# A change to a kernel

A Trainium2 kernel in raw Bass. Each change is traced through the code before it is run; then its result is given, and at the end why.

## The inputs

From the reference program:

~~~python
D_MODEL = 2048
BATCH = 1
SEQ = 256
DEPTH = 1
GRID_W = 64
NA_HEADS = 8
NA_HEAD_DIM = 128
NA_WIDTH = NA_HEADS * NA_HEAD_DIM
NA_MAX_ROWS = 8
NA_COLS = 16
S5_GROUP = 16
S5_GROUPS = 64
S5_WIDTH = S5_GROUP * S5_GROUPS
S5_STATE = 64
D_FF = 256 * (-(-8 * D_MODEL // (3 * 256)))
IN_COLS = 3 * NA_WIDTH + S5_WIDTH + 2 * D_MODEL
LN_EPS = 1e-5
DEEPNORM_ALPHA = (2.0 * DEPTH) ** 0.25
DEEPNORM_BETA = (8.0 * DEPTH) ** -0.25
kernel_name = "hybrid_natten_s5_gated_deepnorm"
_drawn_inputs = setup_inputs
def setup_inputs(seed: int = 0) -> dict:
    key = jax.random.key(seed)
    ks = jax.random.split(key, 32)
    f32 = jnp.float32
    L = DEPTH
    nrm = lambda k, shape, sc: jax.random.normal(k, shape, f32) * sc
    n = jnp.arange(S5_STATE, dtype=f32)
    return {
        "x": nrm(ks[0], (BATCH, SEQ, D_MODEL), 1.0),
        "w_in": nrm(ks[1], (L, D_MODEL, IN_COLS), D_MODEL ** -0.5),
        "b_gate": nrm(ks[2], (L, 2 * D_MODEL), 0.02),
        "na_rpb": nrm(ks[3], (L, NA_HEADS, 2 * NA_MAX_ROWS - 1, 2 * NA_COLS - 1), 0.1),
        "w_na_out": nrm(ks[4], (L, NA_WIDTH, D_MODEL), NA_WIDTH ** -0.5),
        "s5_a_re": -0.5 + nrm(ks[5], (L, 2, S5_GROUPS, S5_STATE), 0.01),
        "s5_a_im": math.pi * n + nrm(ks[6], (L, 2, S5_GROUPS, S5_STATE), 0.01),
        "s5_log_dt": jax.random.uniform(ks[7], (L, 2, S5_GROUPS), f32, math.log(1e-3), math.log(1e-1)),
        "s5_b_re": nrm(ks[8], (L, 2, S5_GROUPS, S5_STATE, S5_GROUP), (2 * S5_GROUP) ** -0.5),
        "s5_b_im": nrm(ks[9], (L, 2, S5_GROUPS, S5_STATE, S5_GROUP), (2 * S5_GROUP) ** -0.5),
        "s5_c_re": nrm(ks[10], (L, 2, S5_GROUPS, S5_GROUP, S5_STATE), (2 * S5_STATE) ** -0.5),
        "s5_c_im": nrm(ks[11], (L, 2, S5_GROUPS, S5_GROUP, S5_STATE), (2 * S5_STATE) ** -0.5),
        "s5_d": nrm(ks[12], (L, S5_GROUPS, S5_GROUP), 1.0),
        "w_glu": nrm(ks[13], (L, S5_WIDTH, S5_WIDTH), S5_WIDTH ** -0.5),
        "b_glu": nrm(ks[14], (L, S5_WIDTH), 0.02),
        "w_s5_out": nrm(ks[15], (L, S5_WIDTH, D_MODEL), S5_WIDTH ** -0.5),
        "w_out": nrm(ks[16], (L, D_MODEL, D_MODEL), DEEPNORM_BETA * D_MODEL ** -0.5),
        "ln1_g": 1.0 + nrm(ks[17], (L, D_MODEL), 0.02),
        "ln1_b": nrm(ks[18], (L, D_MODEL), 0.02),
        "w_ffn_gate": nrm(ks[19], (L, D_MODEL, D_FF), D_MODEL ** -0.5),
        "w_ffn_up": nrm(ks[20], (L, D_MODEL, D_FF), D_MODEL ** -0.5),
        "w_ffn_down": nrm(ks[21], (L, D_FF, D_MODEL), DEEPNORM_BETA * D_FF ** -0.5),
        "ln2_g": 1.0 + nrm(ks[22], (L, D_MODEL), 0.02),
        "ln2_b": nrm(ks[23], (L, D_MODEL), 0.02),
    }
def setup_inputs(seed=0):
    import zlib
    import numpy as np
    out = dict(_drawn_inputs(seed))
    spreads = {}
    factors = {'b_gate': 52.792,
     'na_rpb': 8.0,
     's5_a_re': 64.0,
     's5_a_im': 60.592,
     's5_log_dt': 62.0,
     's5_b_re': 64.0,
     's5_b_im': 64.0,
     's5_c_re': 64.0,
     's5_c_im': 64.0,
     'b_glu': 56.612,
     'ln1_g': 2.712,
     'ln1_b': 2.726,
     'ln2_g': 8.015,
     'ln2_b': 8.153}
    for name, (base, spread) in spreads.items():
        noise = np.random.default_rng([zlib.crc32(name.encode()), seed]).standard_normal(out[name].shape)
        drawn = base * np.exp(spread * noise) if base else spread * noise
        out[name] = __import__('jax').numpy.asarray(drawn.astype(out[name].dtype))
    for name, factor in factors.items():
        out[name] = (out[name] * factor).astype(out[name].dtype)
    return out
~~~

## The kernel

This version passes the check below. Parts that the changes do not touch are left out, as marked.

~~~python
from contextlib import ExitStack
import numpy as np
import concourse.bass as bass
from concourse import mybir
F32 = mybir.dt.float32
F32R = mybir.dt.float32r
I32 = mybir.dt.int32
ALU = mybir.AluOpType
ACT = mybir.ActivationFunctionType
AX = mybir.AxisListType
P = 128
T = 256
TT = T // P
D = 2048
KD = D // P
HEADS = 8
DH = 128
GRID_W = 64
ROWS = T // GRID_W
NA_ROWS = 8
WIN = 16
# ... lines 22 to 27 left out
DFF = 5632
KF = DFF // P
# ... lines 30 to 36 left out
HC = 1024
RAW = 4
SPL = 3
PER_F = 12
TILES = 8
Q = 4
NB = T // Q
# ... lines 44 to 46 left out
BAND, SHIFT = 160, 96
TOK = np.arange(T).reshape(ROWS, GRID_W).T.reshape(-1)
# ... lines 49 to 55 left out
H_WO = H_S5O + KD
H_FF = H_WO + 4 * (KD // 2)
H_DN = H_FF + 4 * KF
H_END = H_DN + 4 * (KF // 2)
# ... lines 60 to 62 left out
N_WO = N_S5O + KD
N_FF = N_WO + 8
N_DN = N_FF + 2 * KF
U_ORDER = [(0, 0), (1, 0), (2, 0), (0, 1), (1, 1), (2, 1)] + [(n, h) for n in range(3, KS) for h in range(2)]
FF_ORDER = [(0, 0), (1, 0), (2, 0), (3, 0), (0, 1), (1, 1), (2, 1), (3, 1), (4, 0), (4, 1), (5, 0), (5, 1)]
LN2_DVE, LN2_POOL = [0, 1, 2, 4, 5, 6], [3, 7]
LN2_BANKS = (0, 1, 2, 3, 6, 7)
U_EVAC = [i + LAG for i, (_, h) in enumerate(U_ORDER) if h == 1]
EXP_C = [1 / 2, 1 / 6, 1 / 24, 1 / 120, 1 / 720, 1 / 5040]
SIN_C = [-1 / 6, 1 / 120, -1 / 5040, 1 / 362880, -1 / 39916800, 1 / 6227020800]
COS_C = [-1 / 2, 1 / 24, -1 / 720, 1 / 40320, -1 / 3628800, 1 / 479001600]
# ... lines 74 to 79 stand in the diff
    with ctx:
        B0 = (nc.sbuf_base + 63) // 32 * 32
        def at(name, shape, dt, kb):
            return nc.alloc_sbuf_tensor_at(name, shape, dt, offset=B0 + int(kb * 1024))
        def sem(name):
            return ctx.enter_context(nc.semaphore(name))
        raw = at("raw", [P, RAW, HC], F32, 0)
        whi = at("whi", [P, SPL, HC], F32R, 16)
        wlo = at("wlo", [P, SPL, HC], F32R, 28)
        act16 = at("act16", [P, KD, 2, T], F32R, 40)
        ident = at("ident", [P, P], F32, 72)
        col = at("col", [P, 80], F32, 72.75)
        stats = at("stats", [P, TT, 4, 6], F32, 73.125)
        lnm = at("lnm", [P, TT, 8], F32, 73.375)
# ... lines 94 to 99 left out
        vout = at("vout", [P, TT, 512], F32, 122)
# ... lines 101 to 124 left out
        vcur = at("vcur", [P, 2, TT, DH], F32, 206.25)
        qk = at("qk", [P, 2, 2, T], F32, 208.25)
        bm = at("bm", [P, 2, TT, BAND], F32, 212.25)
        S = at("S", [P, TT, T + SHIFT], F32, 214.75)
        PT = at("PT", [P, TT, BAND], F32, 217.5)
        sm = at("sm", [P, 4, TT], F32, 220.25)
        act8b = at("act8b", [P, KS, 2, T], F32R, 130)
        mid = at("mid", [P, KF, 2, T], F32R, 74)
        hp = at("hp", [P, TT, D], F32, 162)
        lnrow = at("lnrow", [P, 2, D], F32, 178)
# ... lines 135 to 140 stand in the diff
        usum = at("usum", [P, 2, T], F32, 204)
        ps = [ctx.enter_context(nc.psum_tensor(f"bank{i}", [P, 512], F32)) for i in range(8)]
        VB, YB, AB, WB = 3, 5, 6, 7
        u_dram = nc.dram_tensor("u_dram", [P, KS, T], F32, kind="Internal").ap()
        lam_dram = nc.dram_tensor("lam_dram", [Q - 1, 2 * KS, 2, 4, 2 * NS], F32, kind="Internal").ap()
# ... lines 146 to 148 left out
        hi_ready, lo_ready, w_used = sem("hi_ready"), sem("lo_ready"), sem("w_used")
        uv_copied, loop_copied, res_added = sem("uv_copied"), sem("loop_copied"), sem("res_added")
# ... lines 151 to 182 left out
        stat_ready, sqrt_loaded, var_ready, sd_ready, ln_step, norm_ready = (
            sem(n) for n in ("stat_ready", "sqrt_loaded", "var_ready", "sd_ready", "ln_step", "norm_ready"))
        hT_odd, norm_second = sem("hT_odd"), sem("norm_second")
        hT_psum, hT_f32, hT_hi, hT_lo, h_step = (sem(n) for n in ("hT_psum", "hT_f32", "hT_hi", "hT_lo", "h_step"))
# ... lines 187 to 196 left out
        def bank_of(n):
            if n < N_V:
                return n
            if n < N_LOOP:
                return (0, 1, 2, 5)[n - N_V]
            if n < N_NA1:
                return n % 3
            if n < N_WO:
                return (0, 1, 2, 3, 4, 7)[(n - N_NA1) % 6]
            if n < N_FF:
                return (5, 6, 4, 7, 0, 1, 2, 3)[n - N_WO]
            if n < N_DN:
                return (n - N_FF) % 6
            return (6 + n - N_DN) % 8
        def bank_before(n):
            return next((o for o in range(n - 1, -1, -1) if bank_of(o) == bank_of(n)), None)
        def taken(n):
# ... lines 214 to 217 left out
            if n < N_WO:
                return x_summed, n - N_NA1 + 1
            if n < N_FF:
                return res_added, n - N_WO + 1
            if n < N_DN:
                return (g_silu, mid_ready)[(n - N_FF) % 2], (n - N_FF) // 2 + 1
            return res_added, 8 + n - N_DN + 1
        def in_blocks(v):
            return v.rearrange("p (j r b) -> p j r b", j=Q, r=ROWS)
        def from_tokens(v):
            return v.rearrange("p (b j r) -> p j r b", j=Q, r=ROWS)
        def in_tokens(v):
            return v.rearrange("p (b j r) -> p b j r", j=Q, r=ROWS)
        def from_blocks(v):
            return v.rearrange("p (j r b) -> p b j r", j=Q, r=ROWS)
        def loop_home(f, o):
            if o < 2:
                return qk[:, f % 2, o, :]
            return (ga if o < 4 else gs)[:, 2 * f + o % 2, :]
        @block.sync
        def _(sp):
            def load(m, c):
                if not (isinstance(m, int) and 12 * m + c < RAW):
# ... lines 241 to 254 left out
            def stage_bias(f):
                sp.dma_start(bm[:, f % 2, :, :], bias[f, :, :].rearrange("p (t n) -> p t n", t=TT)
# ... lines 257 to 275 left out
            sp.dma_start(col[:, :], cols).then_inc(col_landed, 16)
# ... lines 277 to 314 left out
            for c in range(H_NA1, H_S5O + KD):
                if c == H_S5O:
                    sp.wait_ge(ys_lo, 2)
                if c in (H_S5O, H_S5O + 2, H_S5O + 4, H_S5O + 6):
                    b = slice(256 * (c - H_S5O), 256 * (c - H_S5O) + 512)
                    sp.dma_start(hp[:, :, b], xtok[:, b].rearrange("(t p) n -> p t n", p=P)).then_inc(xtok_landed, 16)
                if c in (H_S5O + 8, H_S5O + 11):
                    n = (c - H_S5O - 8) // 3
                    sp.dma_start(lnrow[:, n, :], lnrows[n:n + 1, :].to_broadcast([P, D])).then_inc(ln1_landed, 16)
# ... lines 324 to 327 left out
            c0 = H_FF + 4
# ... lines 329 to 332 left out
            sp.dma_start(lnrow[:, 0, :], lnrows[2:3, :].to_broadcast([P, D])).then_inc(ln2_landed, 16)
            sp.dma_start(lnrow[:, 1, 1536:D], lnrows[3:4, 1536:D].to_broadcast([P, 512])).then_inc(ln2_landed, 16)
# ... lines 335 to 340 left out
            for n, i in enumerate(LN2_DVE):
                sp.wait_ge(ln2_dve, n + 1)
                t, b = i // 4, slice(i % 4 * 512, i % 4 * 512 + (256 if i == LN2_DVE[5] else 512))
                sp.dma_start(out[t * P:(t + 1) * P, b], hp[:, t, b]).then_inc(stored, 16)
            t, b = LN2_DVE[5] // 4, slice(LN2_DVE[5] % 4 * 512 + 256, LN2_DVE[5] % 4 * 512 + 512)
            sp.wait_ge(ln2_dve, 7)
            sp.dma_start(out[t * P:(t + 1) * P, b], hp[:, t, b]).then_inc(stored, 16)
# ... lines 348 to 350 left out
        def _(pool):
            pool.memset(ident[:, :], 0.0).then_inc(const_step, 1)
# ... lines 353 to 360 left out
            pool.memset(lnm[:, :, 7:8], 1.0).then_inc(ones_ready, 1)
# ... lines 362 to 423 left out
            pool.wait_ge(hT_psum, 8)
# ... lines 425 to 440 left out
        def _(act):
            def split_hi(m, c):
                act.wait_ge(raw_landed[c % RAW], 48 * m + 16 * (c // RAW + 1))
                if not (isinstance(m, int) and 12 * m + c < SPL):
                    act.wait_ge(w_used, 12 * m + (c - SPL + 1))
                act.activation(whi[:, c % SPL, :], raw[:, c % RAW, :], ACT.Copy).then_inc(hi_ready, 1)
# ... lines 447 to 450 left out
            def turn_sign(f):
                act.wait_ge(bs_staged, 16 * f + 16)
                act.activation(bs[:, 1, :, :], bs[:, 1, :, :], ACT.Copy, scale=-1.0).then_inc(bs_turned, 1)
            def keep_lam():
                act.wait_ge(lam_turned, 1)
                v = ps[WB][:, :].rearrange("p (a r n) -> p a r n", a=2, r=2)
                for r in range(2):
                    act.activation(lamT[:, :, :, r, :], v[:, :, r, :].rearrange("p a (g n) -> p a g n", g=2), ACT.Copy,
                                   scale=(1.0, -1.0)[r]).then_inc(lam_kept, 1)
# ... lines 460 to 470 left out
            def decay_row(f):
# ... lines 472 to 476 left out
                act.activation(rr[:, :, 1:NB], r4[:, TILES * f:TILES * f + TILES].rearrange("p (t o) -> p t o", o=1)
                               .to_broadcast([P, TILES, NB - 1]), ACT.Copy).then_inc(r_ready, 1)
            def mirror(f):
                h = NB // 2
                act.wait_ge(tab_ready, 2 * f + 2)
                act.activation(ef[:, 0, :, 0:h], ef[:, 0, :, NB - 1:h - 1:-1], ACT.Copy).then_inc(e_mirror, 1)
                act.activation(ef[:, 2, :, 0:h], ef[:, 2, :, NB - 1:h - 1:-1], ACT.Copy, scale=-1.0).then_inc(e_mirror, 1)
                act.wait_ge(e_mirror, 2 * f + 2)
                act.activation(ef[:, 1::2, :, :].rearrange("p e t n -> p e (t n)"),
                               ef[:, 2:3, :, :].rearrange("p e t n -> p e (t n)").to_broadcast([P, 2, TILES * NB]), ACT.Copy,
                               scale=-1.0).then_inc(e_ready, 1)
            def keep_lags(f):
# ... lines 489 to 491 left out
                act.activation(lags[:, :, :].rearrange("p m n -> p (m n)"), ps[WB][:, 0:224], ACT.Copy).then_inc(w_evac, 1)
# ... lines 493 to 496 left out
            def cross_in(t, c):
                act.wait_ge(w_used, c + 1)
                act.activation(in_blocks(u[:, t, :]), from_tokens(ps[bank_of(N_U + t)][:, T:2 * T]), ACT.Copy).then_inc(in_cross, 1)
            act.dma_start(scratch[:, 0:3, :], params).then_inc(par_landed, 16)
            for i in range(XP):
                act.wait_ge(x_landed[i], 16)
                act.activation(act16[:, 2 * i:2 * i + 2, 0, :], xraw[:, 2 * i:2 * i + 2, :], ACT.Copy).then_inc(x_hi, 1)
                if i < 2:
                    act.wait_ge(raw_landed[0] if i else half_landed, 16)
                    act.activation(whi[:, 0, 512 * i:512 * i + 512], raw[:, 0, 512 * i:512 * i + 512], ACT.Copy
                                   ).then_inc(hi_ready if i else half_hi, 1)
# ... lines 508 to 535 left out
            def softmax_norm(f):
                act.wait_ge(sum_inv, f + 1)
                for t in range(TT):
                    act.activation(S[:, t, 0:BAND], S[:, t, 0:BAND], ACT.Copy, scale=sm[:, 3, t:t + 1]).then_inc(p_ready, 1)
# ... lines 540 to 544 left out
            def pt_copy(f):
# ... lines 546 to 548 left out
                act.activation(PT[:, :, :], ps[AB][:, :].rearrange("p (t n) -> p t n", t=TT)[:, :, 0:BAND], ACT.Copy).then_inc(pt_ready, 1)
            def attn_hi(f):
                act.wait_ge(pv_done, f + 1)
                act.activation(act8a[:, f, 0, :], ps[AB][:, 0:T], ACT.Copy).then_inc(att_hi, 1)
            def loop_copy(f, o):
                act.wait_ge(w_used, PER_F * f + (H_LOOP + 2 * o + 2))
                if o < 2 and f >= 2:
                    act.wait_ge(sc_ready, f - 1)
                act.activation(loop_home(f, o), ps[bank_of(N_LOOP + o)][:, T:2 * T], ACT.Copy).then_inc(loop_cross, 1)
            for f in range(HEADS):
                for j in range(PER_F):
# ... lines 560 to 569 left out
                    if f == 0:
                        if j == 0:
                            mirror(0)
                        if j == 1:
                            act.wait_ge(w_used, H_V + 16)
                            act.wait_ge(v_stored[0], 16)
                            for t in range(TT):
                                act.activation(vout[:, t, :], ps[bank_of(N_V + 2 + t)][:, :], ACT.Copy).then_inc(uv_copied, 1)
# ... lines 578 to 602 left out
            def cross(n, used):
                act.wait_ge(w_used, used)
# ... lines 605 to 614 left out
                act.activation(xsum[:, k % 4, :], ps[bank_of(n)][:, T:2 * T], ACT.Copy).then_inc(x_cross, 1)
            act.wait_ge(col_landed, 16)
            for j in range(8):
# ... lines 618 to 628 left out
                if j in (2, 3):
                    b = j - 2
                    act.wait_ge(gelu_done, b + 1)
                    act.activation(act8b[:, 4 * b:4 * b + 4, 0, :], u[:, 4 * b:4 * b + 4, :], ACT.Copy).then_inc(ys_hi, 1)
# ... lines 633 to 636 left out
                if j >= 4:
                    for t in (2 * j - 8, 2 * j - 7):
                        g = ga[:, t, :]
                        act.activation(g, g, ACT.Sigmoid, bias=col[:, t:t + 1]).then_inc(ga_sig, 1)
# ... lines 641 to 646 left out
            def glu_split(t):
                act.wait_ge(glu_y, t + 1)
                act.activation(in_tokens(act8b[:, t, 0, :]), from_blocks(u[:, t, :]), ACT.Copy).then_inc(glu_hi, 1)
            def mix_split(t):
                act.wait_ge(mix_ready, t + 1)
                act.activation(act16[:, t, 0, :], ga[:, t, :], ACT.Copy).then_inc(mix_hi, 1)
            for j in range(8):
                split_hi(0, H_GLU + j)
                t = 8 + j
                act.activation(ga[:, t, :], ga[:, t, :], ACT.Sigmoid, bias=col[:, t:t + 1]).then_inc(ga_sig, 1)
# ... lines 657 to 662 left out
            for j in range(8):
# ... lines 664 to 670 left out
                if j == 3:
                    act.wait_ge(w_used, H_NA2)
# ... lines 673 to 675 left out
                for t in (2 * j, 2 * j + 1):
                    act.activation(gs[:, t, :], gs[:, t, :], ACT.Sigmoid, bias=col[:, 16 + t:17 + t]).then_inc(gs_sig, 1)
            for j in range(KD):
                split_hi(0, H_S5O + j)
# ... lines 680 to 682 left out
            for j in range(32):
                split_hi(0, H_WO + j)
                if j < LAG_P:
                    cross(N_WO - LAG_P + j, H_WO - LAG_P + j + 1)
                if j < LAG_P + 1:
                    mix_split(KD - LAG_P - 1 + j)
            def load_sqrt(e):
                if e > 0:
                    act.wait_ge(sqrt_loaded, e)
                act.activation(lnm[:, 0, 5:6], eps1[:, :], ACT.Sqrt).then_inc(sqrt_loaded, 1)
            def mid_split_hi(n, b):
                act.wait_ge(mid_ready, n + 1)
                act.activation(mid[:, bass.ds(n, 1), 0, :], ev2[:, b:b + 1, :], ACT.Copy).then_inc(mid_hi, 1)
            def cross_gate(m, i, b, c):
                act.wait_ge(w_used, 12 * m + (H_FF + c + 1))
                act.activation(gsum[:, b, :], ps[bank_of(N_FF + 2 * i)][:, T:2 * T], ACT.Copy).then_inc(g_cross, 1)
            def cross_up(n, i, b, used):
                act.wait_ge(w_used, used)
                if not isinstance(n, int) or n >= 2:
                    act.wait_ge(mid_ready, n - 1)
                act.activation(usum[:, b, :], ps[bank_of(N_FF + (2 * i + 1) % 6)][:, T:2 * T], ACT.Copy).then_inc(u_cross, 1)
            def gate(n, i, b):
                act.wait_ge(g_summed, n + 1)
                if not isinstance(n, int) or n >= 3:
                    act.wait_ge(mid_ready, n - 2)
                act.activation(ev[:, i, :], gsum[:, b, :], ACT.Silu).then_inc(g_silu, 1)
# ... lines 709 to 737 stand in the diff
                    cross_gate(0, 0, 0, 4)
                if c == 7:
                    gate(0, 0, 0)
                    cross_up(0, 0, 0, H_FF + 6)
                if c == 8:
                    mid_split_hi(0, 0)
                    cross_gate(0, 1, 1, 6)
                if c == 9:
                    gate(1, 1, 1)
                    cross_up(1, 1, 1, H_FF + 8)
# ... lines 748 to 751 left out
            def ff(m, p, count=3):
                for i in range(count):
                    for q in range(4):
                        split_hi(m, H_FF + 4 * i + q)
                        if q == 0:
                            gate(3 * m + i - 1, (i - 1) % 3, (p + i + 1) % 2)
                        if q == 1:
                            cross_up(3 * m + i - 1, (i - 1) % 3, (p + i + 1) % 2, 12 * m + (H_FF + 4 * i))
# ... lines 760 to 764 left out
            with act.Fori(1, KF // 6) as m:
                ff(2 * m, 0)
                ff(2 * m + 1, 1)
            ff(KF // 3, 0, KF % 3)
# ... lines 769 to 780 left out
            act.wait_ge(ln_step, 4)
            root(1, 0)
            for t in range(TT):
# ... lines 784 to 786 left out
                act.activation(mrow[0:2, t, :], ps[4][0:2, t * P:(t + 1) * P], ACT.Copy).then_inc(mrow_ready, 1)
                act.wait_ge(ln_step, 6 + 2 * t)
                v = hp[:, t, 1536:D]
                act.activation(v, v, ACT.Identity, scale=lnm[:, t, 2:3], bias=lnm[:, t, 6:7]).then_inc(ln2_norm, 1)
                if t == 0:
                    root(1, 1)
            for n, i in enumerate(LN2_POOL):
                t, b = i // 4, slice(i % 4 * 512, i % 4 * 512 + 512)
                act.wait_ge(ln2_pool, n + 1)
                act.dma_start(out[t * P:(t + 1) * P, b], hp[:, t, b]).then_inc(pool_stored, 16)
        @block.vector
        def _(dve):
            def split_lo(m, c):
                dve.wait_ge(hi_ready, 12 * m + (c + 1))
                dve.tensor_tensor(wlo[:, c % SPL, :], raw[:, c % RAW, :], whi[:, c % SPL, :].bitcast(F32), ALU.subtract
                                  ).then_inc(lo_ready, 1)
            def low(o, full, hi, s):
                dve.tensor_tensor(o, full, hi.bitcast(F32), ALU.subtract).then_inc(s, 1)
# ... lines 805 to 929 left out
            def form_b(f, part):
                br, bi = (bt[:, i:i + 1, :, :].to_broadcast([P, 2, TILES, NS]) for i in range(2))
                rows = lrow[:, :, :, :, :].rearrange("p d q r n -> p r (d q) n")
                first = pt[:, :, :].rearrange("p (r a) n -> p r (a n)", r=2)
                w = wb[:, :, :, :].rearrange("p r t n -> p r (t n)")
                if part == 0:
# ... lines 936 to 941 left out
                    dve.tensor_tensor(pt[:, :, :].rearrange("p (r a) (b n) -> p r (a b) n", r=2, n=NS), br, rows, ALU.mult).then_inc(bp_prod, 1)
                    dve.tensor_tensor(tmp[:, :, 0:512].rearrange("p r (t n) -> p r t n", n=NS), bi, rows[:, ::-1, :, :], ALU.mult).then_inc(bp_prod, 1)
# ... lines 944 to 949 left out
            def table(f):
                rows = base[:, TILES * f:TILES * f + TILES, :]
# ... lines 952 to 998 left out
            for i in range(XP):
                dve.wait_ge(x_hi, i + 1)
                low(act16[:, 2 * i:2 * i + 2, 1, :], xraw[:, 2 * i:2 * i + 2, :], act16[:, 2 * i:2 * i + 2, 0, :], x_lo)
                if i < 2:
                    b = slice(512 * i, 512 * i + 512)
                    dve.wait_ge(hi_ready if i else half_hi, 1)
# ... lines 1005 to 1007 left out
            for j in range(3, H_V + LAG):
                split_lo(0, j)
                if j in U_EVAC:
                    t = U_EVAC.index(j)
                    dve.wait_ge(in_cross, t + 1)
                    dve.tensor_tensor(in_blocks(u[:, t, :]), from_tokens(ps[bank_of(N_U + t)][:, 0:T]), in_blocks(u[:, t, :]), ALU.add).then_inc(uv_copied, 1)
                parameters(j)
            for j in range(LAG, 16):
# ... lines 1016 to 1023 left out
                if j == 8 + LAG:
                    dve.wait_ge(w_used, H_V + 8)
                    for t in range(TT):
                        dve.tensor_copy(vout[:, t, :], ps[bank_of(N_V + t)][:, :]).then_inc(uv_copied, 1)
# ... lines 1028 to 1079 left out
            def loop_add(f, o):
                v = loop_home(f, o)
                dve.wait_ge(loop_cross, 6 * f + o + 1)
                dve.tensor_tensor(v, ps[bank_of(N_LOOP + o)][:, 0:T], v, ALU.add).then_inc(loop_copied, 1)
# ... lines 1084 to 1113 left out
            def add_cross(n):
                k = n - N_NA1
                dve.wait_ge(x_cross, k + 1)
                dve.tensor_tensor(xsum[:, k % 4, :], ps[bank_of(n)][:, 0:T], xsum[:, k % 4, :], ALU.add).then_inc(x_summed, 1)
# ... lines 1118 to 1185 left out
            def add_residual(n, h, t, b):
                if b == 3 and t == 0:
                    dve.wait_ge(first_row, 1 if n < N_DN else 2)
                else:
                    dve.wait_ge(w_used, h + 1)
                v = hp[:, t, b * 512:(b + 1) * 512]
                dve.scalar_tensor_tensor(out=v, in0=v, scalar=ALPHA, in1=ps[bank_of(n)][:, :], op0=ALU.mult, op1=ALU.add
                                         ).then_inc(res_added, 1)
            def block_stats(n, t, b):
                dve.wait_ge(*taken(n))
                dve.bn_stats(stats[:, t, b, :], hp[:, t, b * 512:(b + 1) * 512]).then_inc(stat_ready, 1)
            def times_gain(t, b):
                v = hp[:, t, b * 512:(b + 1) * 512]
                dve.wait_ge(stat_ready, 8 + 2 * b + t + 1)
                dve.tensor_tensor(v, v, lnrow[:, 0, b * 512:(b + 1) * 512], ALU.mult).then_inc(ln2_gain, 1)
            def variance(ln, t):
                dve.wait_ge(stat_ready, 8 * ln + 7 + t)
                dve.bn_aggr(lnm[:, t, 0:2], stats[:, t, :, :].rearrange("p a b -> p (a b)")).then_inc(var_ready, 1)
            def scale_shift(ln, t):
                o = 6 if ln else 3
                dve.wait_ge(sd_ready, 2 * ln + t + 1)
                dve.reciprocal(lnm[:, t, 2:3], lnm[:, t, 4:5]).then_inc(ln_step, 1)
                dve.wait_ge(ln_step, 4 * ln + 2 * t + 1)
                dve.scalar_tensor_tensor(out=lnm[:, t, o:o + 1], in0=lnm[:, t, 0:1], scalar=-1.0, in1=lnm[:, t, 2:3],
                                         op0=ALU.mult, op1=ALU.mult).then_inc(ln_step, 1)
            for j in range(32):
                split_lo(0, H_WO + j)
# ... lines 1213 to 1218 left out
                if j % 8 == 1 and j > 8:
                    for t in range(TT):
                        b = j // 8 - 1
                        residual(N_WO + 2 * b + t, H_WO + 8 * b + 7, t, b)
            def normalise(b, rows):
# ... lines 1224 to 1258 stand in the diff
                        split_lo(m, H_FF + 4 * i + q)
                        if q == 1:
                            up(3 * m + i - 1, (i - 1) % 3, (p + i + 1) % 2)
                        if q == 3:
                            gate_sum(3 * m + i, i, (p + i) % 2)
                            mid_low(3 * m + i - 1, (i - 1) % 3)
            def gate_sum(n, i, b):
                dve.wait_ge(g_cross, n + 1)
                dve.tensor_tensor(gsum[:, b, :], ps[bank_of(N_FF + 2 * i)][:, 0:T], gsum[:, b, :], ALU.add
                                  ).then_inc(g_summed, 1)
            def up(n, i, b):
                dve.wait_ge(u_cross, n + 1)
                dve.tensor_tensor(usum[:, b, :], ps[bank_of(N_FF + (2 * i + 1) % 6)][:, 0:T], usum[:, b, :], ALU.add
# ... lines 1272 to 1275 left out
            def mid_low(n, r):
                dve.wait_ge(mid_hi, n + 1)
                low(mid[:, bass.ds(n, 1), 1, :], ev2[:, r:r + 1, :], mid[:, bass.ds(n, 1), 0, :], mid_lo)
            for c in range(4, 12):
                split_lo(0, H_FF + c)
# ... lines 1281 to 1297 left out
            def dn_evac(b):
                for t in range(TT):
                    residual(N_DN + 2 * b + t, H_DN + 22 * b + 21, t, b)
            for c in range(4 * (KF // 2)):
                split_lo(0, H_DN + c)
                if c == 1:
                    up(KF - 1, (KF - 1) % 3, (KF - 1) % 2)
                if c == 3:
                    mid_low(KF - 1, (KF - 1) % 3)
# ... lines 1307 to 1313 left out
            residual(N_DN + 6, H_DN + 87, 0, 3)
            variance(1, 0)
            scale_shift(1, 0)
            residual(N_DN + 7, H_DN + 87, 1, 3)
            variance(1, 1)
            for n, i in enumerate(LN2_DVE):
                t, b = i // 4, slice(i % 4 * 512, i % 4 * 512 + 512)
# ... lines 1321 to 1324 left out
                for h in range(2 if n == 5 else 1):
                    w = 256 if n == 5 else 512
                    v = hp[:, t, b.start + h * w:b.start + (h + 1) * w]
                    dve.scalar_tensor_tensor(out=v, in0=v, scalar=lnm[:, t, 2:3], in1=ps[LN2_BANKS[n]][:, h * w:(h + 1) * w],
                                             op0=ALU.mult, op1=ALU.add).then_inc(ln2_dve, 1)
        @block.tensor
        def _(pe):
            def wait_split(m, c):
                pe.wait_ge(lo_ready, 12 * m + (c + 1))
            def prod_w(m, c, act, k0, kn, bank, start, stop, ready=None):
                s = c % SPL
                for i in range(kn):
                    if ready:
                        ready(k0 + i)
                    both = act[:, k0 + i, :, :].rearrange("p h n -> p (h n)")
                    pe.matmul(bank[:, :], whi[:, s, i * P:(i + 1) * P], both, start=start and i == 0, stop=stop and i == kn - 1)
                for i in range(kn):
                    mm = pe.matmul(bank[:, 0:T], wlo[:, s, i * P:(i + 1) * P], act[:, k0 + i, 0, :], start=False,
                                   stop=stop and i == kn - 1, skip_group_check=True)
                mm.then_inc(w_used, 1)
            def prod_b(c, act, k0, banks, start, stop):
                s = c % SPL
                for n in range(2 * TT):
                    t, i = n % 2, n // 2
                    hi, lo = (w[:, s, i * 512:(i + 1) * 512] for w in (whi, wlo))
                    a = act[:, k0 + i, 0, t * P:(t + 1) * P]
                    b = act[:, k0 + i, 1, t * P:(t + 1) * P]
                    pe.matmul(banks[t][:, :], a, hi, start=start and i == 0, stop=False)
# ... lines 1353 to 1359 stand in the diff
                        s = c % SPL
# ... lines 1361 to 1366 stand in the diff
                            pe.matmul(banks[t][:, :], a, hi, start=False, stop=False)
                            pe.matmul(banks[t][:, :], a, lo, start=False, stop=False)
# ... lines 1369 to 1376 stand in the diff
                o = bank_before(n)
                if o is not None:
                    pe.wait_ge(*taken(o))
            def x_split(kt):
                if kt % 2 == 0:
                    pe.wait_ge(x_lo, kt // 2 + 1)
                if kt == 4:
                    wait_split(0, 0)
            def keep_busy(bank, count):
                for i in range(count):
                    pe.matmul(bank[:, 0:T], S[:, 0, 0:P], S[:, 0, 0:T], start=True, stop=True)
            pe.wait_ge(warm_ready, 1)
            keep_busy(ps[7], 7)
            for j, (n, h) in enumerate(U_ORDER):
# ... lines 1391 to 1396 left out
                prod_w(0, j, act16, 8 * h, 8, ps[bank_of(N_U + n)], h == 0, h == 1,
                       x_split if n == 0 else None)
            def turn_lam():
# ... lines 1400 to 1402 left out
                for i in range(4):
                    mm = pe.transpose(ps[WB][:, i * P:(i + 1) * P],
                                      lp[:, i % 2, i // 2 * 2:i // 2 * 2 + 2, :].rearrange("p n g -> p (n g)"), ident[:, :])
                mm.then_inc(lam_turned, 1)
            def blocks(f):
# ... lines 1408 to 1413 left out
                for d in range(2):
                    for r in range(2):
                        for q in range(4):
                            c = cp[:, f % 2, r, 4 * d + q, 0:Q, :]
                            mm = pe.matmul(ps[WB][32 * q:32 * q + 32, (0 if d else 96):(128 if d else 224)], bs[:, r, 4 * d + q, :],
                                           c[:, ::-1, :] if d else c, start=d == 0 and r == 0, stop=d == 1 and r == 1,
                                           skip_group_check=True)
                mm.then_inc(w_round, 1)
            def s5_in(f):
# ... lines 1423 to 1428 left out
                for first in range(2):
                    for n in range(8):
                        q, r = n // 2, n % 2
                        o = r * 4 * NB + q * NB
                        for d in range(2):
                            g = slice(64, 128) if first != d else slice(0, 64)
                            ut = u4[g, f % 2, q, ::-1] if d else u4[g, f % 2, q, :]
                            mm = pe.matmul(ps[VB + d][g, o:o + NB], wb[g, r, 4 * d + q, :], ut, start=True, stop=True)
                            if first == 1 and n == 7:
                                mm.then_inc(v_ready, 1)
            def s5_out(f, d):
# ... lines 1440 to 1450 left out
                for j in range(Q):
                    for r in range(2):
                        for q in range(4):
                            s = sb[:, d, r, q * NB:q * NB + NB - 1]
                            lo = j * NB + (0 if d else 1)
                            mm = pe.matmul(ps[YB][32 * q:32 * q + 32, lo:lo + NB - 1],
                                           cp[:, f % 2, r, 4 * d + q, Q - j if d else j + 1, :], s[:, ::-1] if d else s,
                                           start=False, stop=d == 1 and j == Q - 1 and r == 1, skip_group_check=True)
                mm.then_inc(y_done, 1)
            def scores(f):
# ... lines 1461 to 1463 left out
                for t in range(TT):
                    mm = pe.matmul(ps[AB][:, t * BAND:(t + 1) * BAND], qk[:, f % 2, 0, t * P:(t + 1) * P],
                                   qk[:, f % 2, 1, t * SHIFT:t * SHIFT + BAND],
                                   start=True, stop=True)
                mm.then_inc(sc_ready, 1)
            def transposes(f):
# ... lines 1470 to 1474 left out
                mm = pe.transpose(ps[AB][:, BAND + P:BAND + T], flat[:, T + P:2 * T], ident[:, :])
                mm.then_inc(tr_ready, 1)
            def attend(f):
                pe.wait_ge(pt_ready, f + 1)
                pe.wait_ge(v_staged[f % 2], 16 * (f // 2) + 16)
                for b in range(TT):
                    mm = pe.matmul(ps[AB][:, SHIFT * b:SHIFT * b + BAND], vcur[:, f % 2, b, :], PT[:, b, :], start=b == 0, stop=b == TT - 1,
                                   skip_group_check=True)
                mm.then_inc(pv_done, 1)
# ... lines 1484 to 1522 left out
            def last_head(kt):
                if kt == HEADS - 1:
                    pe.wait_ge(att_lo, HEADS)
            for j in range(24):
# ... lines 1527 to 1535 left out
                prod_w(0, h, act8b if 8 <= j < 16 else act8a, 0, 8, ps[bank_of(n)], True, True,
                       last_head if j == 0 else None)
            for j in range(KD):
# ... lines 1539 to 1542 left out
                prod_w(0, H_S5O + j, act8b, 0, 8, ps[bank_of(N_S5O + j)], True, True)
            for j in range(32 - SPL):
                n = N_WO + 2 * (j // 8)
                if j % 8 == 0:
                    wait_bank(n)
                    wait_bank(n + 1)
                wait_split(0, H_WO + j)
# ... lines 1550 to 1587 stand in the diff
                        n = N_FF + 2 * i + q // 2
                        if q % 2 == 0:
                            pe.wait_ge(g_silu if q == 0 else mid_ready, 3 * m + (i - 2))
                        wait_split(m, H_FF + 4 * i + q)
                        prod_w(m, H_FF + 4 * i + q, act16, 8 * (q % 2), 8, ps[bank_of(n)], q % 2 == 0, q % 2 == 1)
            with pe.Fori(1, KF // 3) as m:
                ff(m)
            ff(KF // 3, KF % 3)
            def turn_shift(t):
                pe.wait_ge(ln_step, 6 + 2 * t)
                pe.transpose(ps[4][0:2, t * P:(t + 1) * P], lnm[:, t, 6:8], ident[:, :]).then_inc(ln2_turned, 1)
            for j in range(4 * (KF // 2) - SPL):
                b, i = divmod(j, KF // 2)
                n = N_DN + 2 * b
                if i == 0:
                    wait_bank(n)
                    wait_bank(n + 1)
                wait_split(0, H_DN + j)
# ... lines 1606 to 1612 stand in the diff
                t, b = i // 4, slice(i % 4 * 512, i % 4 * 512 + 512)
                if n == 3:
                    turn_shift(1)
                pe.wait_ge(mrow_ready, t + 1)
                pe.matmul(ps[LN2_BANKS[n]][:, :], mrow[:, t, :], lnrow[:, 1, b], start=True, stop=True).then_inc(ln2_row, 1)
def kernel(**inputs):
# ... lines 1619 to 1628 left out
    q, k, v, u, g1, g2 = np.split(w, [NW, 2 * NW, 3 * NW, 3 * NW + SW, 3 * NW + SW + D], axis=1)
# ... lines 1630 to 1633 left out
    ff = np.concatenate([kind_a(a["w_ffn_gate"][0]).reshape(KF, 2, P, HC),
                         kind_a(a["w_ffn_up"][0]).reshape(KF, 2, P, HC)], axis=1).reshape(-1, P, HC)
    ff[0:12] = ff[[2 * n + h for n, h in FF_ORDER]]
# ... lines 1637 to 1654 left out
    bias = np.full((HEADS, 2, GRID_W, TT, ROWS, GRID_W), -1e30, np.float32)
    for t in range(TT):
        for rl in range(2):
            row = NA_ROWS - 1 - (2 * t + rl)
            for qc in range(GRID_W):
                c0 = min(max(qc - WIN // 2, 0), GRID_W - WIN)
                bias[:, rl, qc, t, :, c0:c0 + WIN] = rpb[:, row:row + ROWS, c0 - qc + WIN - 1:c0 - qc + 2 * WIN - 1]
    bias = bias.transpose(0, 3, 1, 2, 4, 5).reshape(HEADS, T, T)[:, TOK][:, :, TOK]
    bias = np.stack([bias[:, t * P:(t + 1) * P, t * SHIFT:t * SHIFT + BAND] for t in range(TT)], axis=2).reshape(HEADS, P, TT * BAND)
# ... lines 1664 to 1677 left out
~~~

## The check

Each version is built for the chip and then run in the instruction-level simulator with its race detector on. The run must end, and the outputs must be finite and agree with the reference within bounds. A version can fail by a data race, a semaphore race, a deadlock, NaN or inf, wrong values, a read of memory that it has not written, or a refusal by the build. The simulator fills memory that was never written with NaN and refuses most reads of bytes that still belong to an earlier tile. The race detector takes semaphore waits and drains, with what follows from them, as order. Queue order serves between TensorE's matmuls and transposes, except in the row-tile case below; on another engine it does not order a compute instruction's write after an earlier compute instruction's read, whatever the distance. It also counts as data races, when nothing orders them, two engines on one PSUM bank and 32-partition quadrant, reads included; two matmuls from different row tiles of one tiling mode into one bank and quadrant; and two Pool instructions in which different Q7 cores both read or both write the same 16 partitions, the cores being counted from each operand's start partition. A wait on an engine's compute instruction covers its earlier compute instructions. Most reads of SBUF or PSUM bytes last written under another tensor's name are refused, padding included.

## Change 1, to the kernel above

~~~diff
--- before.py
+++ after.py
@@ -74,6 +74,7 @@
 MAGIC = 12582912.0
 LN2_HI, LN2_LO = 0.693359375, -2.12194440e-4
 TWO_PI = [6.28125, 0.0019340515136718750, 1.2556659146753e-06]
+PART_ACT, PART_DVE = (2, 6, 8, 10), (2, 2, 4, 6)
 ROWS_N = tuple((d, j, j if d else Q - 1 - j) for d in range(2) for j in range(Q) if (j if d else Q - 1 - j) > 0)
 def build(nc, wstream, xT, xtok, b_rows, b_states, c_rows, params, bias, cols, lnrows, out):
     ctx = ExitStack()
@@ -135,6 +136,7 @@
         ev = at("ev", [P, 4, T], F32, 194)
         ev2 = at("ev2", [P, 4, T], F32, 198)
         hT = at("hT", [P, 2, 2, T], F32, 202)
+        hTq = at("hTq", [P, 2, 4, P], F32, 202)
         mrow = at("mrow", [P, TT, P], F32, 206.25)
         xsum = at("xsum", [P, 4, T], F32, 202)
         gsum = at("gsum", [P, 2, T], F32, 202)
@@ -709,29 +711,52 @@
             def root(ln, t):
                 act.wait_ge(var_ready, 2 * ln + t + 1)
                 act.activation(lnm[:, t, 4:5], lnm[:, t, 1:2], ACT.Sqrt, bias=eps1[:, :]).then_inc(sd_ready, 1)
+            def normalise_last(t):
+                v = hp[:, t, 1536:D]
+                act.activation(v, v, ACT.Identity, scale=lnm[:, t, 2:3], bias=lnm[:, t, 3:4]).then_inc(norm_second, 1)
+            def gain_part(m, i):
+                k = 4 * (m % 2) + i
+                act.wait_ge(hT_psum, m + 1)
+                if m >= 2:
+                    act.wait_ge(hT_lo, m - 1)
+                act.activation(hTq[:, m % 2, i, :], ps[4 + m][:, i * P:(i + 1) * P], ACT.Identity, scale=col[:, 40 + k:41 + k],
+                               bias=col[:, 56 + k:57 + k]).then_inc(hT_f32, 1)
+            def part_hi(m):
+                t, k0 = m // 2, 4 * (m % 2)
+                act.wait_ge(hT_f32, PART_ACT[m])
+                act.wait_ge(hT_odd, PART_DVE[m])
+                act.activation(act16[:, k0:k0 + 4, 0, t * P:(t + 1) * P], hTq[:, m % 2, :, :], ACT.Copy).then_inc(hT_hi, 1)
             act.wait_ge(const_step, 2)
             load_sqrt(0)
             root(0, 0)
             for c in range(2):
                 split_hi(0, H_FF + c)
+            for i in range(2):
+                gain_part(0, i)
+            part_hi(0)
+            for i in range(3):
+                gain_part(1, i)
             root(0, 1)
-            def normalise_second(b):
-                v = hp[:, 1, b * 512:(b + 1) * 512]
-                act.activation(v, v, ACT.Identity, scale=lnm[:, 1, 2:3], bias=lnm[:, 1, 3:4]).then_inc(norm_second, 1)
-            act.wait_ge(ln_step, 4)
-            normalise_second(1)
-            for g in range(8):
+            gain_part(1, 3)
+            part_hi(1)
+            split_hi(0, H_FF + 2)
+            for m in (2, 3):
+                for i in range(2):
+                    gain_part(m, i)
+                part_hi(m)
+            for t in range(TT):
+                normalise_last(t)
+            for g in range(4, 8):
                 t = 2 * g
                 act.wait_ge(hT_psum, g + 1)
-                if g >= 2:
-                    act.wait_ge(hT_lo, g - 1)
+                act.wait_ge(hT_lo, g - 1)
                 act.activation(hT[:, g % 2, 0, :], ps[4 + g % 2][:, 0:T], ACT.Identity, scale=col[:, 40 + t:41 + t],
                                bias=col[:, 56 + t:57 + t]).then_inc(hT_f32, 1)
-                act.wait_ge(hT_f32, g + 1)
-                act.wait_ge(hT_odd, g + 1)
+                act.wait_ge(hT_f32, PART_ACT[3] + g - 3)
+                act.wait_ge(hT_odd, PART_DVE[3] + g - 3)
                 act.activation(act16[:, 2 * g:2 * g + 2, 0, :], hT[:, g % 2, :, :], ACT.Copy).then_inc(hT_hi, 1)
-                if g in (3, 5):
-                    split_hi(0, H_FF + 2 + (g - 3) // 2)
+                if g == 4:
+                    split_hi(0, H_FF + 3)
             for c in range(4, 12):
                 split_hi(0, H_FF + c)
                 if c == 6:
@@ -1224,35 +1249,57 @@
                 for t in rows:
                     v = hp[:, t, b * 512:(b + 1) * 512]
                     dve.tensor_scalar(v, v, lnm[:, t, 2:3], lnm[:, t, 3:4], ALU.mult, ALU.add).then_inc(norm_ready, 1)
+            def gain_part(m, i):
+                k = 4 * (m % 2) + i
+                dve.wait_ge(hT_psum, m + 1)
+                if m >= 2:
+                    dve.wait_ge(hT_lo, m - 1)
+                dve.tensor_scalar(hTq[:, m % 2, i, :], ps[4 + m][:, i * P:(i + 1) * P], col[:, 40 + k:41 + k], col[:, 56 + k:57 + k],
+                                  ALU.mult, ALU.add).then_inc(hT_odd, 1)
+            def part_low(m):
+                t, k0 = m // 2, 4 * (m % 2)
+                dve.wait_ge(hT_hi, m + 1)
+                low(act16[:, k0:k0 + 4, 1, t * P:(t + 1) * P], hTq[:, m % 2, :, :], act16[:, k0:k0 + 4, 0, t * P:(t + 1) * P], hT_lo)
             def gain_odd(g):
                 t = 2 * g + 1
                 dve.wait_ge(hT_psum, g + 1)
-                if g > 1:
-                    dve.wait_ge(hT_lo, g - 1)
+                dve.wait_ge(hT_lo, g - 1)
                 dve.tensor_scalar(hT[:, g % 2, 1, :], ps[6 + g % 2][:, 0:T], col[:, 40 + t:41 + t], col[:, 56 + t:57 + t],
                                   ALU.mult, ALU.add).then_inc(hT_odd, 1)
+            def pair_low(g):
+                dve.wait_ge(hT_hi, g + 1)
+                low(act16[:, 2 * g:2 * g + 2, 1, :], hT[:, g % 2, :, :], act16[:, 2 * g:2 * g + 2, 0, :], hT_lo)
             residual(N_WO + 6, H_WO + 31, 0, 3)
             variance(0, 0)
             scale_shift(0, 0)
             dve.wait_ge(ln_step, 2)
             normalise(0, [0])
-            split_lo(0, H_FF)
+            normalise(1, [0])
+            for i in (2, 3):
+                gain_part(0, i)
             residual(N_WO + 7, H_WO + 31, 1, 3)
             variance(0, 1)
-            normalise(1, [0])
+            part_low(0)
             scale_shift(0, 1)
             dve.wait_ge(ln_step, 4)
             normalise(0, [1])
-            gain_odd(0)
-            for g in range(8):
-                if g < 7:
-                    gain_odd(g + 1)
-                dve.wait_ge(hT_hi, g + 1)
-                low(act16[:, 2 * g:2 * g + 2, 1, :], hT[:, g % 2, :, :], act16[:, 2 * g:2 * g + 2, 0, :], hT_lo)
-                if g < 2:
-                    normalise(2 + g, range(TT))
-                if g in (3, 4, 6):
-                    split_lo(0, H_FF + 1 + (g - 2) // 2)
+            normalise(1, [1])
+            part_low(1)
+            for i in (2, 3):
+                gain_part(2, i)
+            part_low(2)
+            for i in (2, 3):
+                gain_part(3, i)
+            split_lo(0, H_FF)
+            part_low(3)
+            split_lo(0, H_FF + 1)
+            normalise(2, range(TT))
+            split_lo(0, H_FF + 2)
+            for g in range(4, 8):
+                gain_odd(g)
+                pair_low(g)
+                if g == 5:
+                    split_lo(0, H_FF + 3)
             def ff(m, p, count=3):
                 for i in range(count):
                     for q in range(4):
@@ -1353,7 +1400,7 @@
                     pe.matmul(banks[t][:, :], a, lo, start=False, stop=False)
                     mm = pe.matmul(banks[t][:, :], b, hi, start=False, stop=stop and i == 1)
                 mm.then_inc(w_used, 1)
-            def prod_b_rows(c0, act, k0, banks, between=None):
+            def prod_b_rows(c0, act, k0, banks, between):
                 for t in range(TT):
                     for m in range(SPL):
                         c = c0 + m
@@ -1361,6 +1408,8 @@
                         if t == 0:
                             wait_split(0, c)
                         for i in range(2):
+                            if t == 1 and 2 * m + i in between:
+                                between[2 * m + i]()
                             hi, lo = (w[:, s, i * 512:(i + 1) * 512] for w in (whi, wlo))
                             a = act[:, k0 + 2 * m + i, 0, t * P:(t + 1) * P]
                             b = act[:, k0 + 2 * m + i, 1, t * P:(t + 1) * P]
@@ -1369,8 +1418,6 @@
                             mm = pe.matmul(banks[t][:, :], b, hi, start=False, stop=m == SPL - 1 and i == 1)
                         if t == 1:
                             mm.then_inc(w_used, 1)
-                            if between and m == SPL - 2:
-                                between()
                     if t == 0:
                         mm.then_inc(first_row, 1)
             def wait_bank(n):
@@ -1550,38 +1597,74 @@
                 if j < 8:
                     pe.wait_ge(mix_lo, 2 * j + 2)
                 prod_b(H_WO + j, act16, 2 * (j % 8), [ps[bank_of(n)], ps[bank_of(n + 1)]], j % 8 == 0, j % 8 == 7)
-            prod_b_rows(H_WO + 32 - SPL, act16, 16 - 2 * SPL, [ps[bank_of(N_WO + 6)], ps[bank_of(N_WO + 7)]])
-            def h_rows(g):
-                pe.wait_ge(norm_ready, (3, 3, 5, 7)[g // 2])
-                if g >= 2:
-                    pe.wait_ge(norm_second, 1)
-                if g < 2:
-                    pe.wait_ge(res_added, 8)
+            def h_part(m):
+                t, k0 = m // 2, 4 * (m % 2)
+                pe.wait_ge(norm_ready, m + 1)
+                if m == 0:
+                    pe.wait_ge(res_added, 4)
+                for i in range(4):
+                    mm = pe.transpose(ps[4 + m][:, i * P:(i + 1) * P], hp[:, t, (k0 + i) * P:(k0 + i + 1) * P], ident[:, :])
+                mm.then_inc(hT_psum, 1)
+            def h_pair(g):
+                if g < 6:
+                    pe.wait_ge(norm_ready, 6)
+                    pe.wait_ge(hT_f32, PART_ACT[g - 2])
+                    pe.wait_ge(hT_odd, PART_DVE[g - 2])
                 else:
-                    pe.wait_ge(hT_f32, g - 1)
-                    pe.wait_ge(hT_odd, g - 1)
+                    pe.wait_ge(norm_second, TT)
+                    pe.wait_ge(hT_f32, PART_ACT[3] + g - 5)
+                    pe.wait_ge(hT_odd, PART_DVE[3] + g - 5)
                 for e in range(2):
                     for t in range(TT):
                         mm = pe.transpose(ps[4 + 2 * e + g % 2][:, t * P:(t + 1) * P],
                                           hp[:, t, (2 * g + e) * P:(2 * g + e + 1) * P], ident[:, :])
                 mm.then_inc(hT_psum, 1)
-            def h_split(kt):
-                if kt % 2 == 0:
-                    if 2 <= kt < 8:
-                        h_rows(2 + kt // 2)
-                    pe.wait_ge(hT_lo, kt // 2 + 1)
-            pe.wait_ge(res_added, 6)
-            keep_busy(ps[0], 9)
-            for g in range(3):
-                h_rows(g)
-            for c, (o, h) in enumerate(FF_ORDER):
+            def hi_part(c, m):
+                t, k0 = m // 2, 4 * (m % 2)
+                rows = slice(t * P, (t + 1) * P)
+                o = ps[bank_of(N_FF + c)][:, :].rearrange("p (h n) -> p h n", h=2)[:, :, rows]
+                pe.wait_ge(hi_ready, H_FF + c + 1)
+                pe.wait_ge(hT_lo, m + 1)
+                for k in range(k0, k0 + 4):
+                    pe.matmul(o, whi[:, (H_FF + c) % SPL, k * P:(k + 1) * P], act16[:, k, :, rows], start=t == 0 and k == 0,
+                              stop=False, skip_group_check=True)
+            def low_part(c):
+                wait_split(0, H_FF + c)
+                for k in range(8):
+                    mm = pe.matmul(ps[bank_of(N_FF + c)][:, 0:T], wlo[:, (H_FF + c) % SPL, k * P:(k + 1) * P], act16[:, k, 0, :],
+                                   start=False, stop=False, skip_group_check=True)
+                mm.then_inc(w_used, 1)
+            def next_pair(k):
+                if k == 4:
+                    h_pair(7)
+            def h_split(k):
+                if k % 2 == 0:
+                    pe.wait_ge(hT_lo, k // 2 + 1)
+            prod_b_rows(H_WO + 32 - SPL, act16, 16 - 2 * SPL, [ps[bank_of(N_WO + 6)], ps[bank_of(N_WO + 7)]], {5: lambda: h_part(0)})
+            h_part(1)
+            pe.wait_ge(res_added, 7)
+            keep_busy(ps[0], 3)
+            for c in range(2):
+                hi_part(c, 0)
+            h_part(2)
+            h_part(3)
+            for c in range(2):
+                hi_part(c, 1)
+            for m in range(2):
+                hi_part(2, m)
+            for m in (2, 3):
+                for c in range(3):
+                    hi_part(c, m)
+            for c in range(3):
+                low_part(c)
+                h_pair(4 + c)
+            for c in range(3, len(FF_ORDER)):
+                o, h = FF_ORDER[c]
                 if h == 0:
                     wait_bank(N_FF + o)
                 wait_split(0, H_FF + c)
                 prod_w(0, H_FF + c, act16, 8 * h, 8, ps[bank_of(N_FF + o)], h == 0, h == 1,
-                       h_split if o == 0 else None)
-                if c < 2:
-                    h_rows(6 + c)
+                       next_pair if c == 3 else h_split if (o, h) == (0, 1) else None)
             def ff(m, count=3):
                 for i in range(count):
                     for q in range(4):
@@ -1606,7 +1689,7 @@
                 if b == 0:
                     pe.wait_ge(mid_lo, 2 * i + 2)
                 prod_b(H_DN + j, mid, 2 * i, [ps[bank_of(n)], ps[bank_of(n + 1)]], i == 0, i == KF // 2 - 1)
-            prod_b_rows(H_END - SPL, mid, KF - 2 * SPL, [ps[bank_of(N_DN + 6)], ps[bank_of(N_DN + 7)]], lambda: turn_shift(0))
+            prod_b_rows(H_END - SPL, mid, KF - 2 * SPL, [ps[bank_of(N_DN + 6)], ps[bank_of(N_DN + 7)]], {4: lambda: turn_shift(0)})
             pe.wait_ge(ones_ready, 1)
             pe.wait_ge(ln2_landed, 48)
             for n, i in enumerate(LN2_DVE):
~~~

### Trace

1. Hunks in order.
- Constants `PART_ACT = (2, 6, 8, 10)`, `PART_DVE = (2, 2, 4, 6)`.
- `hTq` [P,2,4,P] F32 at 202 KiB, over the bytes of `hT`, `xsum`, `gsum`, `usum`.
- ACT: new `normalise_last`, `gain_part`, `part_hi`; reads `ps[4+m]`; `normalise_second` and `act.wait_ge(ln_step, 4)` removed; the g loop runs 4..7; semaphores `hT_psum`, `hT_lo`, `hT_f32`, `hT_odd`, `hT_hi`, `norm_second`.
- DVE: new `gain_part` (reads `ps[4+m]`), `part_low`, `pair_low`; `normalise` and `split_lo` reordered.
- PE: `prod_b_rows` takes `between` as a dict, called at t == 1 before step 2m+i; the old call is removed.
- PE: `h_part`, `h_pair`, `hi_part`, `low_part`; banks 0..2 and 4..7; `keep_busy(ps[0], 3)` after `res_added` 7.
- PE: `turn_shift(0)` at key 4.

2. `hTq` size: 2·4·128·4 = 4096 bytes, 202 to 206 KiB, the same span as `hT` (2·2·256·4). No growth. Writers under the name before `part_hi(m)` reads: m=0 ACT i=0,1 and DVE i=2,3; m=1 ACT i=0..3; m=2,3 as m=0. All four slices of each slot are written. From g=4 the bytes are written as `hT[:, g%2, 0]` and `[.., 1]` before the `hT` read, so names match.

3. Counts. `hT_f32`: 2 after m=0, 6 after m=1, 8, 10; matches `PART_ACT`. `hT_odd`: 2 after m=0, none for m=1, 4, 6; matches `PART_DVE`. For g=4: 11 = 10+1 and 7 = 6+1. Totals of `hT_psum`: four `h_part` plus `h_pair` 4,5,6 and 7 (by `next_pair`) give 8, agreeing with `pool.wait_ge(hT_psum, 8)`.

4. Banks. `N_WO` outputs use (5,6,4,7,0,1,2,3), so `res_added` 1..4 free banks 5,6,4,7, 5..6 free 0,1, 7 frees 2, 8 frees 3. `h_part(0)` writes `ps[4]` after `res_added` 4: covered, and `h_part` 1..3 into banks 5,6,7 follow on PE behind that wait. `hi_part` into banks 0,1,2 follows `pe.wait_ge(res_added, 7)`, which closes those three.

5. Who reads `ps[4]` after `h_part(0)`? ACT `gain_part(0, i)` for i=0,1 reads `ps[4][:, 0:128]` and `[:, 128:256]`, all 128 partitions, after `act.wait_ge(hT_psum, 1)`. DVE `for i in (2, 3): gain_part(0, i)` reads `ps[4][:, 256:384]` and `[:, 384:512]` after `dve.wait_ge(hT_psum, 1)`. Same bank, all four quadrants, two engines.

6. Does anything order the two? ACT's waits before its first `gain_part(0,0)`: `const_step`, `var_ready` 1 in `root(0,0)`, `raw_landed` and `w_used` in `split_hi(0, H_FF)` and `split_hi(0, H_FF+1)`, then `hT_psum` 1. The `w_used` values are c−SPL+1 = H_FF−2 and H_FF−1. With H_FF = H_WO+32, `prod_b_rows` starts at c0 = H_FF−3 and raises `w_used` to H_FF−2 at t=1,m=0 and H_FF−1 at t=1,m=1. These matmuls wait on `lo_ready` for earlier chunks only; none follows from DVE's `gain_part(0,2)`. `var_ready` 1 is raised by `variance(0,0)`, which stands before DVE's gain parts. So ACT is not after DVE's reads.

7. The other direction. DVE before `gain_part(0,2)`: `residual(N_WO+6…)`, `variance(0,0)`, `scale_shift(0,0)` waiting `sd_ready` 1, `ln_step` 2, two `normalise`, `hT_psum` 1. `sd_ready` 1 comes from `root(0,0)`, which precedes ACT's gain parts. DVE first waits on an ACT product later than them at `part_low(0)`, `dve.wait_ge(hT_hi, 1)`, after its own reads. The `hT_lo` wait applies only for `m >= 2`. Both engines are released by the same `hT_psum` increment from `h_part(0)` and read bank 4 with no edge between them. The Trainium skill, PSUM — Partial Sum Buffer, states that a ScalarE read against a VectorE read on one bank and quadrant collides even at disjoint columns, and the check counts it as a data race. The earlier layout kept them apart, ACT on `ps[4 + g % 2]` and DVE on `ps[6 + g % 2]`.

8. Is that point reached? `h_part(0)` sits at key 5 (t=1, m=2, i=1) and waits `norm_ready` 1. That needs `first_row` 1 (raised at the end of t=0), `residual`, `variance`, ACT `root(0,0)`, `scale_shift(0,0)`, `normalise(0,[0])`. `root(0,0)` stands before the `split_hi` calls, and `w_used` H_FF−2, H_FF−1 come before key 5. No cycle blocks the way, so the collision of step 7 is met.

9. m=2 and m=3 repeat it: ACT i=0,1 and DVE i=2,3 on `ps[6]` after `hT_psum` 3, `hT_lo` 1; on `ps[7]` after `hT_psum` 4, `hT_lo` 2. Identical waits on both sides. For m=1 ACT alone reads `ps[5]`.

10. Removed wait `act.wait_ge(ln_step, 4)`. `normalise_last(t)` reads `lnm[:, t, 2:4]`. ACT has waited `hT_psum` 4; `h_part(3)` waited `norm_ready` 4, raised by `normalise(1,[1])` after `dve.wait_ge(ln_step, 4)`. Ordered by that chain, which also covers the stats read of `hp[:, t, 1536:D]` through `var_ready`. `h_pair(6)` waits `norm_second` 2 before reading k=12,13.

11. Deadlock later? ACT `root(0,1)` needs `var_ready` 2, after `residual(N_WO+7)` needing `w_used` H_FF, raised right after `h_part(0)`. DVE `part_low(0)` needs `hT_hi` 1, which precedes `root(0,1)` on ACT. ACT `gain_part(1,0..2)` needs `hT_psum` 2, from `norm_ready` 2, early. `hi_part(c,0)` needs `hi_ready` H_FF+2 and `hT_lo` 1, both available. `hi_part(2, m)` needs `split_hi(0, H_FF+2)`, waiting `w_used` H_FF, and comes after `h_part(3)`. `split_hi(0, H_FF+3)` needs `w_used` H_FF+1 from `low_part(0)`, which precedes `h_pair(4)`. `h_pair(7)` waits `hT_f32` 12, `hT_odd` 8 from g=5, and `split_lo(0, H_FF+3)` follows g=5. The chain completes.

12. Accumulation in `hi_part`: `start` only at t=0,k=0 clears the bank's bits; the t=1 columns find bits clear and overwrite at k=0, then add. `low_part` adds onto 0:T. `act16` overwrite by `part_hi(0)`: k 0..3, while the running `prod_b_rows` reads k 10..15; earlier reads lie behind `hT_psum` 1. The strided output view `p h n` is new; whether the builder accepts it is not decided by the printed lines.

13. `turn_shift(0)` at key 4 (t=1, m=2, i=0) is the position right after m == SPL−2, as before; unchanged behaviour.

14. Weighing. Counts and banks close. The unordered ACT and DVE reads of `ps[4]` after `hT_psum` 1 hold on every schedule, since no semaphore joins them, and come first; `ps[6]` and `ps[7]` repeat the fault later. The run is expected to stop on a PSUM bank conflict reported as a data race.

Verdict before the run: it fails with a data race (chance of passing: 4 in 100).

### Result

The version failed with a data race.

~~~text
PsumBankConflict: PSUM bank conflict (core 0): Activation READ(bank4) and the earlier DVE READ(bank4) both use PSUM bank 4, partitions 0-31, and nothing orders them: the earlier instruction is DVE instruction #801 and engine Activation is only synchronized with DVE instructions through #798.
Prior Instruction I-4750 : DVE TensorScalarPtr wait:S[hT_psum]>=1 out=[dt.float32@hTq_101_set+384:[[1024, 128], [1, 128]]] in=[dt.float32@bank4_set+384:[[512, 128], [1, 128]], dt.float32@col_54_set+43:[[80, 128], [1, 1]], dt.float32@col_54_set+59:[[80, 128], [1, 1]]] op0=AluOpType.mult reverse0=False op1=AluOpType.add reverse1=False apply_transpose=False is_tensor_scalar_addr=False is_scalar_tensor_tensor=False is_tensor_tensor_scan=False negate_second_output=False  update:S[hT_odd]++1
Current Instruction I-2473 : ACT Activation wait:S[hT_psum]>=1 out=[dt.float32@hTq_101_set:[[1024, 128], [1, 128]]] in=[dt.float32@bank4_set:[[512, 128], [1, 128]], dt.float32@col_54_set+56:[[80, 128], [1, 1]], dt.float32@col_54_set+40:[[80, 128], [1, 1]], 0] func=ActivationFunctionType.Identity  update:S[hT_f32]++1
~~~

## Why change 1 failed

Another version passed the same check. Against the failing version (the hunks that bear on the fault; 2 others are left out):

~~~diff
--- before.py
+++ after.py
@@ -232,6 +232,10 @@
             return v.rearrange("p (b j r) -> p b j r", j=Q, r=ROWS)
         def from_blocks(v):
             return v.rearrange("p (j r b) -> p b j r", j=Q, r=ROWS)
+        def part_home(m, i):
+            if m == 1:
+                return ps[5][:, i * P:(i + 1) * P]
+            return ps[4 + i // 2 * 2 + m % 2][:, i % 2 * P:(i % 2 + 1) * P]
         def loop_home(f, o):
             if o < 2:
                 return qk[:, f % 2, o, :]
@@ -719,7 +723,7 @@
                 act.wait_ge(hT_psum, m + 1)
                 if m >= 2:
                     act.wait_ge(hT_lo, m - 1)
-                act.activation(hTq[:, m % 2, i, :], ps[4 + m][:, i * P:(i + 1) * P], ACT.Identity, scale=col[:, 40 + k:41 + k],
+                act.activation(hTq[:, m % 2, i, :], part_home(m, i), ACT.Identity, scale=col[:, 40 + k:41 + k],
                                bias=col[:, 56 + k:57 + k]).then_inc(hT_f32, 1)
             def part_hi(m):
                 t, k0 = m // 2, 4 * (m % 2)
@@ -1254,7 +1258,7 @@
                 dve.wait_ge(hT_psum, m + 1)
                 if m >= 2:
                     dve.wait_ge(hT_lo, m - 1)
-                dve.tensor_scalar(hTq[:, m % 2, i, :], ps[4 + m][:, i * P:(i + 1) * P], col[:, 40 + k:41 + k], col[:, 56 + k:57 + k],
+                dve.tensor_scalar(hTq[:, m % 2, i, :], part_home(m, i), col[:, 40 + k:41 + k], col[:, 56 + k:57 + k],
                                   ALU.mult, ALU.add).then_inc(hT_odd, 1)
             def part_low(m):
                 t, k0 = m // 2, 4 * (m % 2)
@@ -1602,8 +1607,11 @@
                 pe.wait_ge(norm_ready, m + 1)
                 if m == 0:
                     pe.wait_ge(res_added, 4)
+                if m >= 2:
+                    pe.wait_ge(hT_f32, PART_ACT[m - 2])
+                    pe.wait_ge(hT_odd, PART_DVE[m - 2])
                 for i in range(4):
-                    mm = pe.transpose(ps[4 + m][:, i * P:(i + 1) * P], hp[:, t, (k0 + i) * P:(k0 + i + 1) * P], ident[:, :])
+                    mm = pe.transpose(part_home(m, i), hp[:, t, (k0 + i) * P:(k0 + i + 1) * P], ident[:, :])
                 mm.then_inc(hT_psum, 1)
             def h_pair(g):
                 if g < 6:
~~~

`h_part(0)` transposes four 128-column blocks into `ps[4]` and raises `hT_psum` to 1. ACT `gain_part(0, i)` for i = 0, 1 reads columns 0:256 and DVE `gain_part(0, i)` for i = 2, 3 reads 256:512, each behind `wait_ge(hT_psum, m + 1)` with no wait on the other engine's read. The message pairs I-4750 (DVE, `bank4_set+384`, so i = 3, `col` 43 and 59) with I-2473 (ACT, i = 0, `col` 40 and 56).

The rule stands in the check and in the Trainium skill, PSUM — Partial Sum Buffer: two engines may not access one bank and quadrant at once, read against read and at disjoint columns included. The message agrees. A chip would be harmed when the reads overlap: a `PSUM_COLLISION` error and mostly wrong read data.

`part_home` cures it. Its index `4 + i // 2 * 2 + m % 2` puts i = 0, 1 in bank 4 (m = 0, 2) or 5 (m = 3) for ACT, and i = 2, 3 in bank 6 or 7 for DVE; m = 1 stays in `ps[5]`, read by ACT alone. Banks 4, 6 and 5 are now reused, so `h_part` waits for `hT_f32` ≥ 2 or 6 and `hT_odd` ≥ 2 before m = 2, 3.

The trace in hindsight. Steps 5 to 7 decided it: both engines read `ps[4]` after `hT_psum` 1, with no edge either way. The repeats on `ps[6]` and `ps[7]` in step 9 were not run; the passing version splits those banks too.

Step 11 is false in "`hi_part(c,0)` needs `hi_ready` H_FF+2": the wait is `H_FF + c + 1`, so H_FF+1 for c = 0 and H_FF+2 for c = 1.

The doubt in step 12 is settled: the build accepted the strided output view. Step 4 rested on the left-out body of `residual`, step 3 on a `pool.wait_ge(hT_psum, 8)` with left-out surroundings, and step 11's "The chain completes" on left-out lines.

To carry over. When a change splits the evacuation of a PSUM result between ScalarE and VectorE, compute the bank and quadrant each engine reads: disjoint columns of one bank still collide unless a semaphore orders the two reads.
